# Moving the feed-forward weight-block sums from GpSimd to the Vector engine, under one shared semaphore

A Trainium2 kernel in raw Bass, reviewed for correctness before it was run.

## The reference

~~~python
import math
import jax, jax.numpy as jnp
from jax import lax
import numpy as np
D_MODEL = 1024
BATCH = 1
SEQ = 512
DEPTH = 4
DEC_BATCH = 8
DEC_SEQ = 1
PAST_LEN = 256
PAGE_SIZE = 128
N_MIXERS = 3
POOL_WINDOWS = (2, 4, 8, 16)
N_POOL_GROUPS = len(POOL_WINDOWS)
POOL_GROUP = D_MODEL // N_POOL_GROUPS
POOL_HIST = max(POOL_WINDOWS) - 1
CONV_WIDTH = 31
CONV_HIST = CONV_WIDTH - 1
N_HEADS = 8
HEAD_DIM = D_MODEL // N_HEADS
QK_DIM = HEAD_DIM // 2
D_FF = -(-8 * D_MODEL // (3 * 256)) * 256
QBLOCK = 128
NORM_EPS = 1e-6
MASK_VALUE = -1e30
N_POOL_LAYERS = len(range(0, DEPTH, N_MIXERS))
N_CONV_LAYERS = len(range(1, DEPTH, N_MIXERS))
N_ATTN_LAYERS = len(range(2, DEPTH, N_MIXERS))
kernel_name = "pool_conv_diffattn_hybrid_step"
def rmsnorm(x, g):
    xf = x.astype(jnp.float32)
    y = xf * lax.rsqrt(jnp.mean(xf * xf, axis=-1, keepdims=True) + NORM_EPS)
    return (y * g.astype(jnp.float32)).astype(x.dtype)
def layernorm(x, g, b):
    xf = x.astype(jnp.float32)
    mu = jnp.mean(xf, axis=-1, keepdims=True)
    xc = xf - mu
    y = xc * lax.rsqrt(jnp.mean(xc * xc, axis=-1, keepdims=True) + NORM_EPS)
    return (y * g.astype(jnp.float32) + b.astype(jnp.float32)).astype(x.dtype)
def alibi_slopes():
    return jnp.exp2(-8.0 * jnp.arange(1, N_HEADS + 1, dtype=jnp.float32) / N_HEADS)
def pool_mix(u, n_hist, w, scale):
    B, L, D = u.shape
    T = L - n_hist
    uf = u.astype(jnp.float32)
    cs = jnp.concatenate([jnp.zeros((B, 1, D), jnp.float32), jnp.cumsum(uf, axis=1)], axis=1)
    hi = np.arange(n_hist + 1, L + 1)
    diffs = []
    for g, win in enumerate(POOL_WINDOWS):
        lo = np.maximum(hi - win, 0)
        cnt = (hi - lo).astype(np.float32)
        sl = slice(g * POOL_GROUP, (g + 1) * POOL_GROUP)
        mean = (cs[:, hi, sl] - cs[:, lo, sl]) / cnt[None, :, None]
        diffs.append(mean - uf[:, n_hist:, sl])
    d = jnp.stack(diffs, axis=2)
    y = jnp.einsum('btgc,gcd->btgd', d, w.astype(jnp.float32)).reshape(B, T, D)
    return (y * scale.astype(jnp.float32)).astype(u.dtype)
def conv_module(h, hist, w_in, b_in, dw, dw_b, ln_g, ln_b, w_out, b_out):
    a = h @ w_in + b_in
    glu = a[..., :D_MODEL] * jax.nn.sigmoid(a[..., D_MODEL:])
    full = jnp.concatenate([hist, glu], axis=1)
    c = lax.conv_general_dilated(full, dw[:, None, :], window_strides=(1,), padding='VALID',
                                 dimension_numbers=('NWC', 'WIO', 'NWC'),
                                 feature_group_count=D_MODEL) + dw_b
    c = jax.nn.silu(layernorm(c, ln_g, ln_b))
    y = c @ w_out + b_out
    return y, full[:, -CONV_HIST:]
def swiglu(h, w_gate, w_up, w_down):
    return (jax.nn.silu(h @ w_gate) * (h @ w_up)) @ w_down
def diff_project(h, w_qkv, q_norm, k_norm):
    B, T, _ = h.shape
    q, k, v = jnp.split(h @ w_qkv, 3, axis=-1)
    q = rmsnorm(q.reshape(B, T, N_HEADS, 2, QK_DIM), q_norm)
    k = rmsnorm(k.reshape(B, T, N_HEADS, 2, QK_DIM), k_norm)
    v = v.reshape(B, T, N_HEADS, HEAD_DIM)
    return q, k, v
def diff_core(q, k, v, q_pos, k_pos, lam):
    s = jnp.einsum('bqhcd,bkhcd->bhcqk', q, k).astype(jnp.float32) * (QK_DIM ** -0.5)
    dist = (q_pos[:, None] - k_pos[None, :]).astype(jnp.float32)
    s = s - alibi_slopes()[None, :, None, None, None] * dist
    s = jnp.where(dist >= 0, s, MASK_VALUE)
    p = jax.nn.softmax(s, axis=-1)
    a = p[:, :, 0] - lam * p[:, :, 1]
    return jnp.einsum('bhqk,bkhd->bqhd', a.astype(v.dtype), v)
def diff_output(o, subln, w_o, lambda_init):
    B, T = o.shape[:2]
    o = rmsnorm(o, subln) * (1.0 - lambda_init)
    return o.reshape(B, T, D_MODEL) @ w_o
def setup_inputs(seed: int = 0) -> dict:
    key = jax.random.key(seed)
    ks = iter(jax.random.split(key, 40))
    f32 = jnp.float32
    def nrm(shape, scale):
        return jax.random.normal(next(ks), shape, f32) * scale
    n_pages = PAST_LEN // PAGE_SIZE
    n_used = DEC_BATCH * n_pages
    n_phys = n_used + n_used // 4
    perm = jax.random.permutation(next(ks), n_phys)
    page_table = perm[:n_used].reshape(DEC_BATCH, n_pages).astype(jnp.int32)
    return {
        "x_prompt": nrm((BATCH, SEQ, D_MODEL), 1.0),
        "x_sample": nrm((DEC_BATCH, DEC_SEQ, D_MODEL), 1.0),
        "state_pool": nrm((N_POOL_LAYERS, DEC_BATCH, POOL_HIST, D_MODEL), 1.0),
        "state_conv": nrm((N_CONV_LAYERS, DEC_BATCH, CONV_HIST, D_MODEL), 0.5),
        "cache_k": nrm((N_ATTN_LAYERS, n_phys, PAGE_SIZE, N_HEADS, 2, QK_DIM), 1.0),
        "cache_v": nrm((N_ATTN_LAYERS, n_phys, PAGE_SIZE, N_HEADS, HEAD_DIM), 1.0),
        "page_table": page_table,
        "norm_mix": 1.0 + nrm((DEPTH, D_MODEL), 0.05),
        "norm_ffn": 1.0 + nrm((DEPTH, D_MODEL), 0.05),
        "pool_w": nrm((N_POOL_LAYERS, N_POOL_GROUPS, POOL_GROUP, POOL_GROUP), POOL_GROUP ** -0.5),
        "pool_scale": 1.0 + nrm((N_POOL_LAYERS, D_MODEL), 0.1),
        "conv_w_in": nrm((N_CONV_LAYERS, D_MODEL, 2 * D_MODEL), D_MODEL ** -0.5),
        "conv_b_in": nrm((N_CONV_LAYERS, 2 * D_MODEL), 0.01),
        "conv_dw": nrm((N_CONV_LAYERS, CONV_WIDTH, D_MODEL), CONV_WIDTH ** -0.5),
        "conv_dw_b": nrm((N_CONV_LAYERS, D_MODEL), 0.01),
        "conv_ln_g": 1.0 + nrm((N_CONV_LAYERS, D_MODEL), 0.05),
        "conv_ln_b": nrm((N_CONV_LAYERS, D_MODEL), 0.01),
        "conv_w_out": nrm((N_CONV_LAYERS, D_MODEL, D_MODEL), D_MODEL ** -0.5),
        "conv_b_out": nrm((N_CONV_LAYERS, D_MODEL), 0.01),
        "attn_w_qkv": nrm((N_ATTN_LAYERS, D_MODEL, 3 * D_MODEL), D_MODEL ** -0.5),
        "attn_q_norm": 1.0 + nrm((N_ATTN_LAYERS, QK_DIM), 0.05),
        "attn_k_norm": 1.0 + nrm((N_ATTN_LAYERS, QK_DIM), 0.05),
        "attn_lq1": nrm((N_ATTN_LAYERS, QK_DIM), 0.1),
        "attn_lk1": nrm((N_ATTN_LAYERS, QK_DIM), 0.1),
        "attn_lq2": nrm((N_ATTN_LAYERS, QK_DIM), 0.1),
        "attn_lk2": nrm((N_ATTN_LAYERS, QK_DIM), 0.1),
        "attn_subln": 1.0 + nrm((N_ATTN_LAYERS, HEAD_DIM), 0.05),
        "attn_w_o": nrm((N_ATTN_LAYERS, D_MODEL, D_MODEL), D_MODEL ** -0.5),
        "ffn_w_gate": nrm((DEPTH, D_MODEL, D_FF), D_MODEL ** -0.5),
        "ffn_w_up": nrm((DEPTH, D_MODEL, D_FF), D_MODEL ** -0.5),
        "ffn_w_down": nrm((DEPTH, D_FF, D_MODEL), D_FF ** -0.5),
    }
def reference(x_prompt, x_sample, state_pool, state_conv, cache_k, cache_v, page_table,
              norm_mix, norm_ffn, pool_w, pool_scale,
              conv_w_in, conv_b_in, conv_dw, conv_dw_b, conv_ln_g, conv_ln_b, conv_w_out, conv_b_out,
              attn_w_qkv, attn_q_norm, attn_k_norm, attn_lq1, attn_lk1, attn_lq2, attn_lk2,
              attn_subln, attn_w_o, ffn_w_gate, ffn_w_up, ffn_w_down):
    xp, xs = x_prompt, x_sample
    Bp, Tp, _ = xp.shape
    Bs, Ts, _ = xs.shape
    past = page_table.shape[1] * PAGE_SIZE
    pool_p, pool_s, conv_p, conv_s = [], [], [], []
    kp_rows, vp_rows, ks_rows, vs_rows = [], [], [], []
    ia = ib = ic = 0
    for i in range(DEPTH):
        kind = i % N_MIXERS
        hp = rmsnorm(xp, norm_mix[i])
        hs = rmsnorm(xs, norm_mix[i])
        if kind == 0:
            yp = pool_mix(hp, 0, pool_w[ia], pool_scale[ia])
            full_s = jnp.concatenate([state_pool[ia], hs], axis=1)
            ys = pool_mix(full_s, POOL_HIST, pool_w[ia], pool_scale[ia])
            pool_p.append(hp[:, -POOL_HIST:])
            pool_s.append(full_s[:, -POOL_HIST:])
            ia += 1
        elif kind == 1:
            cargs = (conv_w_in[ib], conv_b_in[ib], conv_dw[ib], conv_dw_b[ib],
                     conv_ln_g[ib], conv_ln_b[ib], conv_w_out[ib], conv_b_out[ib])
            yp, hist_p = conv_module(hp, jnp.zeros((Bp, CONV_HIST, D_MODEL), hp.dtype), *cargs)
            ys, hist_s = conv_module(hs, state_conv[ib], *cargs)
            conv_p.append(hist_p)
            conv_s.append(hist_s)
            ib += 1
        else:
            lambda_init = 0.8 - 0.6 * math.exp(-0.3 * i)
            lam = (jnp.exp(jnp.sum(attn_lq1[ic].astype(jnp.float32) * attn_lk1[ic].astype(jnp.float32)))
                   - jnp.exp(jnp.sum(attn_lq2[ic].astype(jnp.float32) * attn_lk2[ic].astype(jnp.float32)))
                   + lambda_init)
            q, k, v = diff_project(hp, attn_w_qkv[ic], attn_q_norm[ic], attn_k_norm[ic])
            nb = Tp // QBLOCK
            qb = q.reshape(Bp, nb, QBLOCK, N_HEADS, 2, QK_DIM).transpose(1, 0, 2, 3, 4, 5)
            posb = jnp.arange(Tp).reshape(nb, QBLOCK)
            kpos = jnp.arange(Tp)
            ob = lax.map(lambda a: diff_core(a[0], k, v, a[1], kpos, lam), (qb, posb))
            o = ob.transpose(1, 0, 2, 3, 4).reshape(Bp, Tp, N_HEADS, HEAD_DIM)
            yp = diff_output(o, attn_subln[ic], attn_w_o[ic], lambda_init)
            kp_rows.append(k)
            vp_rows.append(v)
            qn, kn, vn = diff_project(hs, attn_w_qkv[ic], attn_q_norm[ic], attn_k_norm[ic])
            k_past = cache_k[ic][page_table].reshape(Bs, past, N_HEADS, 2, QK_DIM)
            v_past = cache_v[ic][page_table].reshape(Bs, past, N_HEADS, HEAD_DIM)
            k_all = jnp.concatenate([k_past, kn.astype(k_past.dtype)], axis=1)
            v_all = jnp.concatenate([v_past, vn.astype(v_past.dtype)], axis=1)
            os_ = diff_core(qn, k_all, v_all, past + jnp.arange(Ts), jnp.arange(past + Ts), lam)
            ys = diff_output(os_, attn_subln[ic], attn_w_o[ic], lambda_init)
            ks_rows.append(kn)
            vs_rows.append(vn)
            ic += 1
        xp = xp + yp
        xs = xs + ys
        xp = xp + swiglu(rmsnorm(xp, norm_ffn[i]), ffn_w_gate[i], ffn_w_up[i], ffn_w_down[i])
        xs = xs + swiglu(rmsnorm(xs, norm_ffn[i]), ffn_w_gate[i], ffn_w_up[i], ffn_w_down[i])
    return (xp, xs, jnp.stack(pool_p), jnp.stack(pool_s), jnp.stack(conv_p), jnp.stack(conv_s),
            jnp.stack(kp_rows), jnp.stack(vp_rows), jnp.stack(ks_rows), jnp.stack(vs_rows))
_drawn_inputs = setup_inputs
def setup_inputs(seed=0):
    import zlib
    import numpy as np
    out = dict(_drawn_inputs(seed))
    spreads = {}
    factors = {'conv_b_in': 5.381,
     'conv_dw_b': 5.619,
     'conv_ln_b': 8.0,
     'conv_b_out': 6.76,
     'attn_q_norm': 3.366,
     'attn_lq1': 4.852,
     'attn_lk1': 200.0,
     'attn_lq2': 61.032,
     'attn_lk2': 64.0,
     'attn_subln': 3.813}
    for name, (base, spread) in spreads.items():
        noise = np.random.default_rng([zlib.crc32(name.encode()), seed]).standard_normal(out[name].shape)
        drawn = base * np.exp(spread * noise) if base else spread * noise
        out[name] = __import__('jax').numpy.asarray(drawn.astype(out[name].dtype))
    for name, factor in factors.items():
        out[name] = (out[name] * factor).astype(out[name].dtype)
    return out
~~~

## The kernel before

This version passed the check below.

Parts that the change does not touch are left out, as marked.

~~~python
import math
from contextlib import ExitStack
import numpy as np
import concourse.bass as bass
from concourse import mybir
F32 = mybir.dt.float32
F32R = mybir.dt.float32r
I32 = mybir.dt.int32
ALU = mybir.AluOpType
ACT = mybir.ActivationFunctionType
AX = mybir.AxisListType
P = 128
D = 1024
KT = D // P
SEQ, DEC = 512, 8
T = SEQ + DEC
HALF = T // 2
FF = 2816
FT = FF // P
HEADS, QK = 8, 64
PAST, PAGE = 256, 128
WINDOWS = (2, 4, 8, 16)
HIST_P, HIST_C, TAPS = 15, 30, 31
EPS = 1e-6
LAMBDA_INIT = 0.8 - 0.6 * math.exp(-0.3 * 2)
SCALE = QK ** -0.5
TAIL_P = HIST_P + DEC
TAIL_C = HIST_C + DEC
FH = 11
PLAIN = 4
PAIRS_OF = (range(0, FH - PLAIN), range(FH - PLAIN, 2 * FH - PLAIN))
PAIRS = 2 * FH - PLAIN
LOADS, DOWN, DOWN_M = [], [], []
# ... lines 34 to 41 left out
FFN_UNITS, FFN_TILES = _u, _m
UNIT_LOAD = {at_[1]: l for l, at_ in enumerate(LOADS) if at_[0] == "unit"}
PAIR_LOAD = {at_[1]: l for l, at_ in enumerate(LOADS) if at_[0] == "pair" and at_[2] == 0}
ORDER = [("pool0", 2, 8), ("ffn0", FFN_UNITS, FFN_TILES), ("conv_in", 16, 16), ("conv_out", 8, 8),
         ("ffn1", FFN_UNITS, FFN_TILES), ("qkv", 24, 24), ("w_o", 8, 8),
         ("ffn2", FFN_UNITS, FFN_TILES), ("pool1", 2, 8), ("ffn3", FFN_UNITS, FFN_TILES)]
UNIT, TILE = {}, {}
# ... lines 49 to 52 left out
UNITS = _u
V_MIX, V_FFN, V_PSCALE, V_BIN, V_DWB, V_LNG, V_LNB, V_BOUT, V_DW, V_QN, V_KN, V_SUB = (
    0, 32, 64, 80, 96, 104, 112, 120, 128, 376, 377, 378)
C_ID, C_BLK, C_DIST, C_POS, C_SEL, C_HALF, C_DIAG = 0, 128, 256, 768, 1024, 1056, 1058
N_CONST = C_DIAG + 32
BAND = P + max(WINDOWS)
B_MAIN, B_EDGE, B_HIST, B_SMP, B_OWN = 0, 4 * BAND, 4 * BAND + 64, 4 * BAND + 96, 4 * BAND + 104
N_BAND = B_OWN + KT
SS, ROOT, RSTD = 0, 5, 10
def sample_row(b, h=0):
    return 32 * (b % 4) + HEADS * (b // 4) + h
KEY_BANKS = DEC * HEADS // 2
TURN_BANK = (0, 1, 2, 0, 1, 2, 3, 1)
def key_takes(n):
    return n // 3 + 1 if n % 3 == 2 else 2 * (n // 3) + n % 3 + 1
class At:
# ... lines 69 to 73 left out
    def v(self):
        return self.start if self.i is None else self.i * self.step + self.start
    def slot(self, depth):
        assert self.step % depth == 0
        return self.start % depth
    def turn(self, depth):
        assert self.step % depth == 0
        return At(self.start // depth, self.step // depth, self.i)
def raw_of(n):
# ... lines 83 to 87 left out
    return n + off
def raw_of_pair(layer, j):
    return At(UNIT[f"ffn{layer}"] + (len(LOADS) - FFN_UNITS) * layer + PAIR_LOAD[j])
def at(start, step, i):
# ... lines 92 to 96 left out
XIN = {1: 0, 2: 1, 3: 2, 4: 3, 5: 4, 7: 5}
PIECES = (((0, 0), (P, 1)), ((0, 2),), ((0, 3),))
MIX = {"pool0": 0, "conv": 9, "attn": 17, "pool1": 26}
VEC_LOADS = (8, 7)
DVE_TILES, POOL_TILES, PE_TILES = (1, 3), (0, 2), (4, 5, 6, 7)
SHIFTS, ROUNDS = 4, 8
ZW = SEQ + SHIFTS * (ROUNDS - 1)
TAPS_IN_LOOP = (0, 4, 10, 17, 23, 30, 46, 62)
PRODUCTS_IN_LOOP = (4, 12, 20, 28, 36, 44, 56, 62)
BY_SP = 8
DIAGONALS_AT = (1, 6, 11, 20)
STORED = {"pool0": 2, "conv": 4, "attn": 4 + 2 * HEADS, "pool1": 6 + 2 * HEADS, "end": 4 + 2 * HEADS + 2 * KT}
# ... lines 109 to 135 left out
def trunk_step(nc, x_prompt, x_sample, state_pool, state_conv, cache_k, cache_v, page_table,
# ... lines 137 to 143 left out
    with ctx:
# ... lines 145 to 165 left out
        sq = fixed("sq", [P, 2, T])
        raw = fixed("raw", [P, 4, 1024])
        w_hi = [fixed(f"w_hi{s}", [P, 1024], F32R) for s in range(2)]
        w_lo = [fixed(f"w_lo{s}", [P, 1024], F32R) for s in range(2)]
# ... lines 170 to 213 left out
        take = overlay(stage_at)
        w_sum = take("w_sum", [P, 4, 512])
        begun = [take(f"begun{n}", [P, HALF]) for n in range(3)]
        with_t1 = take("with_t1", [P, HALF])
# ... lines 218 to 251 left out
        POOL_IN = ((x_rows, xs_rows, hist_rows, band_c, stage), (x_turned, xs_l, hist_l, band_l, rows_l))
# ... lines 253 to 305 left out
        R = P
# ... lines 307 to 321 left out
        k_place = v_page[0:2] + in_xin[0:2] + in_mix
        w_o_slot = raw_of(At(UNIT["w_o"])).slot(4)
        assert w_o_slot <= 2
        in_raw = raw[:, w_o_slot:w_o_slot + 2, :]
        v_place = [in_xin[2], v_page[0], v_page[1], v_page[2], in_raw, v_page[3], in_xin[0], in_xin[1]]
        y_sb = nc.alloc_sbuf_tensor_at("y_sb", [P, KT, SEQ + P], F32, offset=xin_at)
        acc = nc.alloc_psum_tensor("acc", [P, 4, 512], F32)
        pair = nc.alloc_psum_tensor("pair", [P, 2, 512], F32)
        bank6 = nc.alloc_psum_tensor("bank6", [P, 512], F32)
        bank7 = nc.alloc_psum_tensor("bank7", [P, 512], F32)
        bank = [bank6, bank7]
        def sem(name):
            return ctx.enter_context(nc.semaphore(name))
        landed = [sem(f"landed{s}") for s in range(4)]
        split_hi, split_lo = sem("split_hi"), sem("split_lo")
        units_done = sem("units_done")
# ... lines 338 to 345 left out
        ident_in, lam_in, hist_in = sem("ident_in"), sem("lam_in"), sem("hist_in")
        rows_in = [sem(f"rows_in{s}") for s in range(5)]
        gains_in = [sem(f"gains_in{q}") for q in range(2)]
        consts_in, bands_in, ss_ready, root_ready = sem("consts_in"), sem("bands_in"), sem("ss_ready"), sem("root_ready")
        band_act, band_dve, band_full = sem("band_act"), sem("band_dve"), sem("band_full")
        hist_done = sem("hist_done")
        smp_full, smp_ready, state_ready = sem("smp_full"), sem("smp_ready"), sem("state_ready")
        ready0 = sem("ready0")
        stored, moved, last_stored = sem("stored"), sem("moved"), sem("last_stored")
        act_seq, dve_seq, pool_seq = sem("act_seq"), sem("dve_seq"), sem("pool_seq")
        mix_hi_ok, mix_lo_ok = sem("mix_hi_ok"), sem("mix_lo_ok")
        glu_ready, gate_ready = sem("glu_ready"), sem("gate_ready")
        conv_dve_ready, conv_pe_ready, conv_s_ready = sem("conv_dve_ready"), sem("conv_pe_ready"), sem("conv_s_ready")
        prod_ready, prod_added = sem("prod_ready"), sem("prod_added")
        glu_in_act = sem("glu_in_act")
        taps_ready, taps_in, glu_in = sem("taps_ready"), sem("taps_in"), [sem(f"glu_in{n}") for n in range(2)]
        conv_summed, csq_added = sem("conv_summed"), sem("csq_added")
        diag_ready, tile_stacked = sem("diag_ready"), sem("tile_stacked")
        cmean, cent, csq, cvar, crstd, cnorm, cact = (
            sem(n) for n in ("cmean", "cent", "csq", "cvar", "crstd", "cnorm", "cact"))
        nsq_ready, nrm_ready, nrm_ln, nrm_exp = sem("nsq_ready"), sem("nrm_ready"), sem("nrm_ln"), sem("nrm_exp")
        qkn_ready, t_ready, t_taken = sem("qkn_ready"), sem("t_ready"), sem("t_taken")
        qk_ready, s_taken, max_ready, exp_done, a_ready, at_ready, at_taken, pv_done = (
            sem(n) for n in ("qk_ready", "s_taken", "max_ready", "exp_done", "a_ready", "at_ready", "at_taken", "pv_done"))
        bias_ready, o_taken, osq_done, oss_done, saved_s = (
            sem(n) for n in ("bias_ready", "o_taken", "osq_done", "oss_done", "saved_s"))
        rows_stored = [sem(f"rows_stored{s}") for s in range(2)]
        kpage_in = [sem(f"kpage_in{s}") for s in range(DEC)]
        vpage_in = [sem(f"vpage_in{s}") for s in range(DEC)]
        keys_turned, keys_act, keys_dve, keys_scored, dec_zeroed, factors_ok, weighted = (
            sem(n) for n in ("keys_turned", "keys_act", "keys_dve", "keys_scored", "dec_zeroed", "factors_ok", "weighted"))
        s_rows_full, dec_max_ok, dec_exp_ok, select_ok, a_dec_full, a_cols_ok = (
            sem(n) for n in ("s_rows_full", "dec_max_ok", "dec_exp_ok", "select_ok", "a_dec_full", "a_cols_ok"))
        rows_s_full, rows_s_taken, os_in_ok, os_sq_ok, os_scaled, os_back = (
            sem(n) for n in ("rows_s_full", "rows_s_taken", "os_in_ok", "os_sq_ok", "os_scaled", "os_back"))
        roots_in, roots_ok, o_scaled, o_back, lam_sums, lam_exps = (
            sem(n) for n in ("roots_in", "roots_ok", "o_scaled", "o_back", "lam_sums", "lam_exps"))
        block = ctx.enter_context(nc.Block())
        blk_hi, blk_lo, blk_done = sem("blk_hi"), sem("blk_lo"), sem("blk_done")
        w_summed_pool, w_summed_dve = sem("w_summed_pool"), sem("w_summed_dve")
        x_scaled, x_summed = sem("x_scaled"), sem("x_summed")
        xs_hi_ok, xs_lo_ok = sem("xs_hi_ok"), sem("xs_lo_ok")
        begun_ok, joined = sem("begun_ok"), sem("joined")
        XS = ((xn0, xn0_hi, xn0_lo, slice(0, 4)), (xn0, xn0_hi, xn0_lo, slice(4, 8)), (xt, xt_hi, xt_lo, 1),
              (xt, xt_hi, xt_lo, 0), (xt, xt_hi, xt_lo, 2))
        XS = [(own[:, k], hi[:, k], lo[:, k]) for own, hi, lo, k in XS]
        XS += [(xn1[:, 4:8], late_hi[:, 1], late_lo[:, 1]), (xt3[:], late_hi[:, 0], late_lo[:, 0])]
        X_SUMMED = (0, 0, 2, 1, 4, 0, 3)
        X_READ = (1, 3, 3, 2, 4, 0, 3)
        BLOCK_W = [(t[:, 0, :], t[:, 1, :]) for t in (block0, block1, block2)]
        BLOCK_W += [(w_hi[b // 2][:, b % 2 * 512:b % 2 * 512 + 512], w_lo[b // 2][:, b % 2 * 512:b % 2 * 512 + 512]) for b in range(4)]
        EARLY_W = [(t[:, 0, :], t[:, 1, :]) for t in early]
        W_SUM = (None, None, 1, 0, 2, 3, None)
        def block_bank(J, b):
            return (pair[:, J % 2, 0:HALF], bank6[:, 0:HALF], None, acc[:, 2, 0:HALF], None, acc[:, 3, 0:HALF], None)[b if b % 2 else 0]
        def block_w(j, b):
            return EARLY_W[b - 1] if j == 0 and b in (1, 2) else BLOCK_W[b]
        def block_of(b, q):
            if b < 2:
                return raw[:, q.slot(4), 512 * b:512 * b + 512]
            if b == 6:
                return raw[:, (q + 1).slot(4), 512:1024]
            return w_sum[:, W_SUM[b], :]
        def smp_bank(q):
            return acc[:, 1, :] if q else bank7[:]
        def halves(t):
            return t.rearrange("p (h c) -> p h c", h=2)
        TP = {"start": 0, "conv": 12, "pool1": 18, "end": 34}
        @block.sync
        def _(sp):
            def into_raw(slot, src, cols):
                sp.dma_start(raw[:, slot, 0:cols].rearrange("p (k c) -> p k c", c=src.shape[-1]), src).then_inc(landed[slot], 16)
            def load(n, src, cols=1024):
                if n.start >= 4:
                    sp.wait_ge(split_lo, n.start - 3)
                into_raw(raw_of(n).slot(4), src, cols)
            def tiles(w, k0, k1, col):
                return w[k0 * P:k1 * P, col].rearrange("(k p) c -> p k c", p=P)
            def load_pool(q):
                for u in range(2):
                    load(At(UNIT[f"pool{q}"] + u), pool_w[q, 2 * u:2 * u + 2].rearrange("g (k p) c -> p (g k) c", p=P))
            def load_ffn(layer):
# ... lines 428 to 434 left out
                for l, (kind, n, g) in enumerate(LOADS):
# ... lines 436 to 439 left out
                    else:
                        sp.wait_ge(blk_lo, 7 * (PAIRS * layer + n4 + 1))
                    if kind == "pair":
                        src = gate_up(g, PLAIN + n)
# ... lines 444 to 523 left out
            load_ffn(2)
            sp.wait_ge(blk_done, 7 * 3 * PAIRS)
            sp.dma_start(band_l[:], shape_constants[:, N_CONST:N_CONST + N_BAND]).then_inc(bands_in, 16)
            sp.dma_start(hist_l[:], state_pool[1].rearrange("b j d -> (b j) d")).then_inc(hist_in, 16)
# ... lines 528 to 539 left out
        def _(pe):
            def half_products(m, h, w_tile, s, k_hi, k_lo, start, stop):
                b = 2 * m.slot(2) + h
                for t, (w, v) in enumerate(((w_hi[s], k_hi), (w_hi[s], k_lo), (w_lo[s], k_hi))):
                    last = pe.matmul(acc[:, b, 0:HALF], w[:, w_tile * P:(w_tile + 1) * P],
# ... lines 545 to 551 left out
            def unit(n, m, hi, lo, k0=0, k1=KT, kn_=KT, before=None):
# ... lines 553 to 555 left out
                for k in range(k0, k1):
                    if before is not None:
                        before(k)
                    last = tile_products(m, k - k0, n.slot(2), hi[:, k, :], lo[:, k, :], k == 0, k == kn_ - 1)
                last.then_inc(units_done, 1)
            def means(r):
# ... lines 562 to 595 left out
            def pool(q):
# ... lines 597 to 615 left out
                def group(g):
# ... lines 617 to 619 left out
                    for mt in range(2):
# ... lines 621 to 625 left out
                        for k in range(2):
                            last = tile_products(m, ((g % 2) * 2 + k) * 2 + mt, n.slot(2),
                                                 mix_hi[:, 2 * g + k, :], mix_lo[:, 2 * g + k, :], k == 0, k == 1)
                        last.then_inc(units_done if (g % 2, mt) == (1, 1) else tile_done, 1)
# ... lines 630 to 698 left out
            def ffn(layer):
# ... lines 700 to 703 left out
                def block(J, b):
                    pe.wait_ge(blk_lo, 7 * J + b + 1)
                    pe.wait_ge(xs_lo_ok, 7 * layer + b + 1)
                    hi, lo = block_w(J - PAIRS * layer, b)
                    _, x_hi, x_lo = XS[b]
                    for k in range(4):
# ... lines 710 to 714 left out
                def seven_blocks(j, tiles_done):
                    J = PAIRS * layer + j
# ... lines 717 to 775 left out
            def conv_mixer():
# ... lines 777 to 847 left out
                for k in range(KT + 2):
                    for i, t in ((0, k), (1, k - 2)):
                        if 0 <= t < KT:
# ... lines 851 to 860 left out
                            else:
                                last = tile_products(At(m0 + i), t, At(u + i).slot(2), mix_hi[:, t, :], mix_lo[:, t, :], t == 0, t == KT - 1)
                            if t == KT - 1:
                                last.then_inc(units_done, 1)
                for i in range(2, KT):
                    unit(At(u + i), At(m0 + i), mix_hi, mix_lo)
            def attention():
# ... lines 868 to 1054 left out
                def half_unit(i, h):
                    n, m = At(UNIT["w_o"] + i), At(TILE["w_o"] + i)
                    for k in range(KT):
# ... lines 1058 to 1060 left out
                        if (i, h) == (0, 0) and k >= 6:
                            pe.wait_ge(mix_lo_ok, MIX["attn"] + k + 1)
                        last = half_products(m, h, k, n.slot(2), mix_hi[:, k, :], mix_lo[:, k, :], k == 0, k == KT - 1)
                    return last
                pe.wait_ge(split_lo, UNIT["w_o"] + 2)
# ... lines 1066 to 1091 left out
        def _(act):
# ... lines 1093 to 1097 left out
            def split(n, cols=1024):
                q = raw_of(n)
                act.wait_ge(landed[q.slot(4)], (q.turn(4).v + 1) * 16)
                if n.start >= 2:
                    act.wait_ge(units_done, (n + -1).v)
                act.activation(w_hi[n.slot(2)][:, 0:cols], raw[:, q.slot(4), 0:cols], ACT.Copy).then_inc(split_hi, 1)
            def squares(r, m, c):
                if r > 1 or m.start >= 2:
# ... lines 1106 to 1186 left out
                high(6)
                high(7)
                if q == 0:
                    take_tile(8, 6, bank6[:])
                    take_tile(9, 7, bank7[:])
                    take_batch(10, vec[:, P:2 * P], bank6[:, 0:P])
                    take_batch(11, vec[:, 2 * P:379], bank7[:, 0:123])
                next_tile(4)
                next_tile(5)
                high_next(6)
                high_next(7)
                squares(r, At(6), 6)
                split(At(u + 3))
                squares(r, At(7), 7)
            def take_tile(n, k, src):
                take_batch(n, x[:, k, 0:SEQ], src)
            def ffn(layer):
                u, m0, r = UNIT[f"ffn{layer}"], TILE[f"ffn{layer}"], 2 * layer + 1
                token_scale(r)
                if layer == 0:
                    act.wait_ge(lam_sums, 2)
                    act.activation(lam_tmp[:, QK:QK + 2], lam_tmp[:, QK:QK + 2], ACT.Exp).then_inc(lam_exps, 1)
                if layer == 2:
                    act.wait_ge(stored, 16 * STORED["attn"])
                if layer % 3 == 0:
                    act.wait_ge(state_ready, 2 * (layer // 3) + 2)
                def x_high(b):
                    act.wait_ge(x_scaled, layer + 1)
                    if X_SUMMED[b]:
                        act.wait_ge(x_summed, 4 * layer + X_SUMMED[b])
                    own, hi, _ = XS[b]
                    act.activation(hi, own, ACT.Copy).then_inc(xs_hi_ok, 1)
                def high(j, b):
                    q, J = raw_of_pair(layer, j), PAIRS * layer + j
                    if b < 2:
                        act.wait_ge(landed[q.slot(4)], (q.turn(4).v + 1) * 16)
                    elif b == 6:
                        act.wait_ge(landed[(q + 1).slot(4)], ((q + 1).turn(4).v + 1) * 16)
                    else:
                        act.wait_ge(w_summed_dve if b in (2, 5) else w_summed_pool, 2 * J + (1 if b < 4 else 2))
                    act.activation(block_w(j, b)[0], block_of(b, q), ACT.Copy).then_inc(blk_hi, 1)
                def h_high(f):
                    act.wait_ge(h_ready, FT * layer + f + 1)
                    act.activation(h_hi[:, f % FH, :], h2[:], ACT.Copy).then_inc(h_hi_ok, 1)
                for c in range(PLAIN):
                    n, f = At(u + 2 * c), FT * layer + c
                    if c + 1 < PLAIN:
                        split(n + 2)
                    else:
                        for b in range(3):
                            high(0, b)
                    act.wait_ge(evacuated, m0 + 2 * c + 1)
                    act.activation(silu2[:], gate_n[:], ACT.Silu).then_inc(sg_ready, 1)
                    if c + 1 < PLAIN:
                        split(n + 3)
                    else:
                        for b in (3, 4):
                            high(0, b)
                        x_high(4)
                        act.wait_ge(units_done, u + 2 * PLAIN)
                        for b in (5, 6):
                            x_high(b)
                            high(0, b)
                    h_high(c)
                    for b in ((), (0,), (1, 2, 3), ())[c]:
                        x_high(b)
                def join(j, ahead, last):
                    J, f = PAIRS * layer + j, PLAIN + j
                    for b in range(7):
                        if b == 3:
                            act.wait_ge(joined, 4 * J + 1)
                            act.activation(silu2[:, 0:HALF], silu2[:, 0:HALF], ACT.Silu)
                        if b == 6:
                            act.wait_ge(joined, 4 * J + 4)
                            act.activation(silu2[:, HALF:T], silu2[:, HALF:T], ACT.Silu).then_inc(sg_ready, 1)
                        act.wait_ge(blk_done, 7 * J + b + 1)
                        if b in (0, 2, 4):
                            if J:
                                act.wait_ge(joined, 4 * J - 3 + b // 2)
# ... lines 1266 to 1538 left out
        def _(dve):
# ... lines 1540 to 1544 left out
            def split(n, cols=1024):
                dve.wait_ge(split_hi, (n + 1).v)
                if n.start >= 2:
                    dve.wait_ge(units_done, (n + -1).v)
                dve.tensor_tensor(w_lo[n.slot(2)][:, 0:cols], raw[:, raw_of(n).slot(4), 0:cols],
                                  w_hi[n.slot(2)][:, 0:cols].bitcast(F32), ALU.subtract).then_inc(split_lo, 1)
            def accumulator(m):
                b = 2 * m.slot(2)
                return acc[:, b:b + 2, 0:HALF]
            def next_low(xi, m, gain):
                dve.wait_ge(xin_hi_ok, m.v + (8 * xi + 1))
                g = vec[:, gain + m.start:gain + m.start + 1] if m.i is None else vec[:, bass.ds((m + gain).v, 1)]
                dve.scalar_tensor_tensor(tile_of(xin_lo, m), tile_of(x, m), g, tile_of(xin_hi, m).bitcast(F32),
                                         ALU.mult, ALU.subtract).then_inc(xin_lo_ok, 1)
            def pool(q):
                u, m0, mix = UNIT[f"pool{q}"], TILE[f"pool{q}"], MIX[f"pool{q}"]
                gain = V_MIX + 24 * q
                band = POOL_IN[q][3]
                def low(m):
                    dve.wait_ge(mix_hi_ok, mix + m + 1 + (m > 1))
                    dve.scalar_tensor_tensor(mix_lo[:, m, 0:SEQ], pair[:, m % 2, :], vec[:, gain + m:gain + m + 1],
                                             mix_hi[:, m, 0:SEQ].bitcast(F32), ALU.mult, ALU.subtract).then_inc(mix_lo_ok, 1)
                def update(m):
                    if m % 4 == 3:
# ... lines 1569 to 1621 left out
                dve.wait_ge(mix_hi_ok, mix + 3)
                dve.tensor_tensor(mix_lo[:, :, SEQ:T], smp_diff[:], mix_hi[:, :, SEQ:T].bitcast(F32), ALU.subtract)\
                   .then_inc(mix_lo_ok, 1)
                low(2)
# ... lines 1626 to 1646 left out
                low_next(2)
                low_next(3)
                update(6)
                update(7)
                for m in range(4, KT):
                    low_next(m)
                split(At(u + 3))
                if q == 0:
                    dve.wait_ge(rows_in[4], 16)
                    state_rows(0)
            def lambdas():
                dve.wait_ge(lam_exps, 1)
                step(dve.tensor_tensor(neg_lam[:], lam_tmp[:, QK + 1:QK + 2], lam_tmp[:, QK:QK + 1], ALU.subtract))
                step(dve.tensor_scalar(neg_lam[:], neg_lam[:], -LAMBDA_INIT, None, ALU.add))
                step(dve.tensor_scalar(sub_gain[:], vec[:, V_SUB:V_SUB + 1], 1.0 - LAMBDA_INIT, None, ALU.mult))
                dve.wait_ge(consts_in, 16)
                step(dve.scalar_tensor_tensor(half_sign[:], const[:, C_HALF + 1:C_HALF + 2], neg_lam[:], const[:, C_HALF:C_HALF + 1],
                                              ALU.mult, ALU.add))
            def ffn(layer):
                u, m0, r = UNIT[f"ffn{layer}"], TILE[f"ffn{layer}"], 2 * layer + 1
                dve.wait_ge(rstd_ready, r + 1)
                if layer == 2:
                    dve.wait_ge(stored, 16 * STORED["attn"])
                if layer % 3 == 0:
                    dve.wait_ge(state_ready, 2 * (layer // 3) + 2)
                def scaled(k):
                    g = vec[:, V_FFN + 8 * layer + k:V_FFN + 8 * layer + k + 1]
                    for h, to in enumerate((xn0, xn1)):
                        cols = slice(h * HALF, (h + 1) * HALF)
                        last = dve.scalar_tensor_tensor(to[:, k, :], x[:, k, cols], g, rstd[:, cols], ALU.mult, ALU.mult)
                    return last
                def x_low(b):
                    dve.wait_ge(xs_hi_ok, 7 * layer + b + 1)
                    if X_READ[b]:
                        dve.wait_ge(x_summed, 4 * layer + X_READ[b])
                    own, hi, lo = XS[b]
                    dve.tensor_tensor(lo, own, hi.bitcast(F32), ALU.subtract).then_inc(xs_lo_ok, 1)
                def w_sum_2(j):
                    q, J = raw_of_pair(layer, j), PAIRS * layer + j
                    dve.wait_ge(landed[q.slot(4)], (q.turn(4).v + 1) * 16)
                    dve.wait_ge(w_summed_pool, 2 * J + 1)
                    dve.tensor_tensor(w_sum[:, 1, :], w_sum[:, 0, :], raw[:, q.slot(4), 0:512], ALU.subtract).then_inc(w_summed_dve, 1)
                def w_sum_4(j):
                    q, J = raw_of_pair(layer, j), PAIRS * layer + j
                    dve.wait_ge(w_summed_dve, 2 * J + 1)
                    dve.tensor_tensor(w_sum[:, 3, :], raw[:, q.slot(4), 512:1024], w_sum[:, 1, :], ALU.subtract).then_inc(w_summed_dve, 1)
                def low(j, b):
                    dve.wait_ge(blk_hi, 7 * (PAIRS * layer + j) + b + 1)
                    hi, lo = block_w(j, b)
                    dve.tensor_tensor(lo, block_of(b, raw_of_pair(layer, j)), hi.bitcast(F32), ALU.subtract).then_inc(blk_lo, 1)
                def h_low(f):
                    dve.wait_ge(h_hi_ok, FT * layer + f + 1)
                    dve.tensor_tensor(h_lo[:, f % FH, :], h2[:], h_hi[:, f % FH, :].bitcast(F32), ALU.subtract).then_inc(h_lo_ok, 1)
                for c in range(PLAIN):
                    n, f = At(u + 2 * c), FT * layer + c
                    if c + 1 == PLAIN:
                        w_sum_2(0)
                        w_sum_4(0)
                    dve.wait_ge(units_done, n.start + 1)
                    if c:
                        dve.wait_ge(sg_ready, f)
                    dve.tensor_tensor(halves(gate_n[:]), accumulator(At(0)), halves(rstd[:]), ALU.mult).then_inc(evacuated, 1)
                    if c + 1 < PLAIN:
                        split(n + 2)
                    else:
                        for b in range(4):
                            low(0, b)
                    if c == 0:
                        for k in range(4):
                            scaled(k)
                    dve.wait_ge(units_done, n.start + 2)
                    dve.tensor_tensor(halves(up2[:]), accumulator(At(1)), halves(rstd[:]), ALU.mult).then_inc(evacuated, 1)
                    if c + 1 == PLAIN:
                        low(0, 4)
                        x_low(4)
                        for b in (5, 6):
                            x_low(b)
                            low(0, b)
                        w_sum_2(1)
                    dve.wait_ge(sg_ready, f + 1)
                    dve.wait_ge(evacuated, m0 + 2 * c + 2)
                    dve.tensor_tensor(h2[:], up2[:], silu2[:], ALU.mult).then_inc(h_ready, 1)
                    if c + 1 < PLAIN:
                        split(n + 3)
                    h_low(c)
                    if c == 0:
                        for k in range(4, KT):
                            last = scaled(k)
                        last.then_inc(x_scaled, 1)
                    for b in ((), (0,), (1, 2, 3), ())[c]:
                        x_low(b)
                def join(j, ahead, last):
                    J, f = PAIRS * layer + j, PLAIN + j
                    gate_0, only_t1, gate_1 = (block_bank(J, b) for b in (1, 3, 5))
                    for b in range(7):
# ... lines 1742 to 1825 left out
            def conv_mixer():
# ... lines 1827 to 1894 left out
                for k in range(KT):
                    dve.tensor_tensor(halves(conv[:, k, :]), halves(conv[:, k, :]), acc[:, 0:2, 0:HALF], ALU.subtract).then_inc(cent, 1)
                dve.wait_ge(crstd, 1)
                for j in range(KT + 2):
                    if j < KT:
                        dve.tensor_tensor(glu[:, j, 0:T], conv[:, j, :], sq[:, 0, :], ALU.mult).then_inc(cnorm, 1)
                    if j >= 2:
                        k = j - 2
                        dve.wait_ge(mix_hi_ok, MIX["conv"] + k + 1)
                        dve.tensor_tensor(mix_lo[:, k, :], conv[:, k, :], mix_hi[:, k, :].bitcast(F32), ALU.subtract).then_inc(mix_lo_ok, 1)
                u = UNIT["conv_out"]
                for i in range(KT):
# ... lines 1907 to 1911 left out
            def attention():
# ... lines 1913 to 2030 left out
                def head_low(h):
                    dve.wait_ge(mix_hi_ok, MIX["attn"] + 1 + h)
                    dve.scalar_tensor_tensor(mix_lo[:, h, 0:SEQ], acc[:, TURN_BANK[h], :], sub_gain[:], mix_hi[:, h, 0:SEQ].bitcast(F32),
                                             ALU.mult, ALU.subtract).then_inc(mix_lo_ok, 1)
                dve.wait_ge(roots_ok, 1)
                factors(o_tmp[:, 2, :], o_tmp[:, 0, :], o_tmp[:, 1, :], o_max[:].rearrange(flat))
# ... lines 2037 to 2073 left out
                for t in range(2):
                    here = slice(SEQ + 4 * t, SEQ + 4 * t + 4)
                    ins = dve.scalar_tensor_tensor(mix_lo[:, :, here],
                                                   bank7[:, 0:R].rearrange("p (g u h) -> p u h g", g=4, u=4)[:, t], sub_gain[:],
                                                   mix_hi[:, :, here].bitcast(F32), ALU.mult, ALU.subtract)
                ins.then_inc(mix_lo_ok, 1)
                u = UNIT["w_o"]
# ... lines 2081 to 2094 left out
        def _(pool_e):
# ... lines 2096 to 2117 left out
                pool_e.wait_ge(state_ready, 2 * q + 2)
                pool_e.dma_start(pool_state_p[q, 0], out[P - HIST_P:P, :]).then_inc(stored, 16)
                pool_e.dma_start(pool_state_s[q, :, HIST_P - 1, :], out[0:DEC, :]).then_inc(stored, 16)
            def store_stage(b, hist, states_p, states_s):
                pool_e.wait_ge(tp_taken, b)
                pool_e.dma_start(states_p, stage[0:hist, :]).then_inc(stored, 16)
                pool_e.dma_start(states_s, stage[hist:hist + DEC, :]).then_inc(stored, 16)
            pool_e.memset(avg[:], 1.0 / D).then_inc(ready0, 1)
            pool_e.memset(eps[:], EPS).then_inc(ready0, 1)
            for rows_s in (ks, vs):
                step(pool_e.memset(rows_s[:], 0.0))
            row = [0]
            def rows(src):
                n = src.shape[0]
                r = row[0]
                while n:
                    t, p0 = divmod(r, P)
                    k = min(n, P - p0)
                    pool_e.dma_start(vec_rows[p0:p0 + k, t, :], src[src.shape[0] - n:src.shape[0] - n + k, :])\
                          .then_inc(vecs_in[t > 0], 16)
                    r, n = r + k, n - k
                row[0] = r
            for src in (norm_mix, norm_ffn, pool_scale, conv_b_in, conv_dw_b, conv_ln_g, conv_ln_b, conv_b_out,
                        conv_dw[0]):
                rows(src.rearrange("l (k p) -> (l k) p", p=P))
            for j, src in enumerate((attn_q_norm, attn_k_norm)):
                for c in range(2):
                    pool_e.dma_start(vec_rows[120 + j:121 + j, 2, c * QK:(c + 1) * QK], src).then_inc(vecs_in[1], 16)
            pool_e.dma_start(vec_rows[122:123, 2, :], attn_subln).then_inc(vecs_in[1], 16)
            for j, src in enumerate((attn_lq1, attn_lk1, attn_lq2, attn_lk2)):
                pool_e.dma_start(lam_rows[:, j, :], src[0].partition_broadcast(P)).then_inc(lam_in, 16)
            def ffn(layer):
                pool_e.wait_ge(x_scaled, layer + 1)
                pool_e.wait_ge(stored, 16 * STORED[("pool0", "conv", "attn", "pool1")[layer]])
                for to, a, b, made in ((xt[:, 0], xn1[:, 0:4], xn0[:, 0:4], 0), (xt[:, 1], xn1[:, 4:8], xt[:, 0], 1),
                                 (xt3[:], xn0[:, 4:8], xt[:, 1], 2), (xt[:, 2], xn1[:, 4:8], xn1[:, 0:4], 0)):
                    if made:
                        pool_e.wait_ge(x_summed, 4 * layer + made)
                    pool_e.tensor_tensor(to, a, b, ALU.subtract).then_inc(x_summed, 1)
                for j in range(PAIRS):
                    q, J = raw_of_pair(layer, j), PAIRS * layer + j
                    gate, up = (raw[:, (q + g).slot(4), :] for g in range(2))
                    pool_e.wait_ge(landed[(q + 1).slot(4)], ((q + 1).turn(4).v + 1) * 16)
                    if J:
                        pool_e.wait_ge(blk_lo, 7 * J - 3)
                    pool_e.tensor_tensor(w_sum[:, 0, :], up[:, 0:512], up[:, 512:1024], ALU.add).then_inc(w_summed_pool, 1)
                    pool_e.wait_ge(landed[q.slot(4)], (q.turn(4).v + 1) * 16)
                    if J:
                        pool_e.wait_ge(blk_lo, 7 * J - 2)
                    pool_e.tensor_tensor(w_sum[:, 2, :], gate[:, 0:512], up[:, 0:512], ALU.subtract).then_inc(w_summed_pool, 1)
            for q in range(2):
                if q:
                    state_rows(1)
                add_squares(6 * q + 1)
                if q == 0:
                    state_rows(0)
                ffn(3 * q)
                if q:
                    break
                add_squares(2)
                def diagonals(j):
                    pool_e.tensor_tensor(diag_z[j % 3][:], const[:, C_DIAG:C_DIAG + 32].unsqueeze(1).unsqueeze(1).to_broadcast([P, ROUNDS, 4, 32]),
                                         taps_z[:, :, :, j].rearrange("p c r -> p r c").unsqueeze(3).to_broadcast([P, ROUNDS, 4, 32]),
                                         ALU.mult).then_inc(diag_ready, 1)
                pool_e.wait_ge(consts_in, 16)
                for t, i in enumerate(POOL_TILES):
                    out = conv[:, i, 0:SEQ]
                    for w in range(1, TAPS):
                        p = (TAPS - 1) * t + w - 1
                        if t == 1 and w in DIAGONALS_AT:
                            j = DIAGONALS_AT.index(w)
                            if j == 0:
                                pool_e.wait_ge(taps_in, 256)
                            if j == 3:
                                pool_e.wait_ge(tile_stacked, 1)
                            diagonals(j)
                        pool_e.wait_ge(prod_ready, TAPS * t + w + 1)
                        if w > 1:
                            pool_e.wait_ge(prod_added, p)
                        pool_e.tensor_tensor(out, out, prod_p[:, p % 3, :], ALU.add).then_inc(prod_added, 1)
                for k in (2, 4):
                    pool_e.wait_ge(csq, k + 1)
                    pool_e.tensor_tensor(glu[:, k, 0:T], glu[:, k - 1, 0:T], glu[:, k, 0:T], ALU.add).then_inc(csq_added, 1)
                store_stage(TP["conv"] + 6, HIST_C, conv_state_p[0, 0], conv_state_s[0, :, HIST_C - 1, :])
                add_squares(3)
                ffn(1)
                add_squares(4)
                k_out = k_rows_p[0, 0].rearrange("(b p) h c d -> p b h (c d)", p=P)
                v_out = v_rows_p[0, 0].rearrange("(b p) h d -> p b h d", p=P)
# ... lines 2207 to 2259 left out
OUTPUTS = (("y_prompt", (1, SEQ, D)), ("y_sample", (DEC, 1, D)),
# ... lines 2261 to 2264 left out
INPUTS = ("x_prompt", "x_sample", "state_pool", "state_conv", "cache_k", "cache_v", "page_table",
# ... lines 2266 to 2269 left out
def kernel(**inputs):
# ... lines 2271 to 2274 left out
    for name in INPUTS:
        a = np.ascontiguousarray(inputs[name])
        arrays[f"in_{name}"] = a
        args.append(nc.dram_tensor(f"in_{name}", a.shape, mybir.dt.from_np(a.dtype), kind="ExternalInput").ap())
    arrays["in_shape_constants"] = constants()
    args.append(nc.dram_tensor("in_shape_constants", (P, N_CONST + N_BAND), F32, kind="ExternalInput").ap())
    for name, shape in OUTPUTS:
        args.append(nc.dram_tensor(f"out_{name}", shape, F32, kind="ExternalOutput").ap())
# ... lines 2283 to 2286 left out
~~~

## The change

The seven-block matrix products in the feed-forward layers need four sums of weight quarters per gate/up pair. Two were formed on GpSimd and two on the Vector engine, with a semaphore hand-over between them for each pair. The change forms all four on the Vector engine inside `w_sum_2` and `w_sum_4`. They are counted on a single semaphore `w_summed`, four increments per pair, and the GpSimd pair loop with its waits is dropped.

~~~diff
--- before.py
+++ after.py
@@ -381,10 +381,9 @@
         roots_in, roots_ok, o_scaled, o_back, lam_sums, lam_exps = (
             sem(n) for n in ("roots_in", "roots_ok", "o_scaled", "o_back", "lam_sums", "lam_exps"))
         block = ctx.enter_context(nc.Block())
         blk_hi, blk_lo, blk_done = sem("blk_hi"), sem("blk_lo"), sem("blk_done")
-        w_summed_pool, w_summed_dve = sem("w_summed_pool"), sem("w_summed_dve")
-        x_scaled, x_summed = sem("x_scaled"), sem("x_summed")
+        w_summed, x_scaled, x_summed = sem("w_summed"), sem("x_scaled"), sem("x_summed")
         xs_hi_ok, xs_lo_ok = sem("xs_hi_ok"), sem("xs_lo_ok")
         begun_ok, joined = sem("begun_ok"), sem("joined")
         XS = ((xn0, xn0_hi, xn0_lo, slice(0, 4)), (xn0, xn0_hi, xn0_lo, slice(4, 8)), (xt, xt_hi, xt_lo, 1),
               (xt, xt_hi, xt_lo, 0), (xt, xt_hi, xt_lo, 2))
@@ -1222,9 +1221,9 @@
                         act.wait_ge(landed[q.slot(4)], (q.turn(4).v + 1) * 16)
                     elif b == 6:
                         act.wait_ge(landed[(q + 1).slot(4)], ((q + 1).turn(4).v + 1) * 16)
                     else:
-                        act.wait_ge(w_summed_dve if b in (2, 5) else w_summed_pool, 2 * J + (1 if b < 4 else 2))
+                        act.wait_ge(w_summed, 4 * J + (3, 1, 2, 4)[b - 2])
                     act.activation(block_w(j, b)[0], block_of(b, q), ACT.Copy).then_inc(blk_hi, 1)
                 def h_high(f):
                     act.wait_ge(h_ready, FT * layer + f + 1)
                     act.activation(h_hi[:, f % FH, :], h2[:], ACT.Copy).then_inc(h_hi_ok, 1)
@@ -1682,15 +1681,19 @@
                     own, hi, lo = XS[b]
                     dve.tensor_tensor(lo, own, hi.bitcast(F32), ALU.subtract).then_inc(xs_lo_ok, 1)
                 def w_sum_2(j):
                     q, J = raw_of_pair(layer, j), PAIRS * layer + j
-                    dve.wait_ge(landed[q.slot(4)], (q.turn(4).v + 1) * 16)
-                    dve.wait_ge(w_summed_pool, 2 * J + 1)
-                    dve.tensor_tensor(w_sum[:, 1, :], w_sum[:, 0, :], raw[:, q.slot(4), 0:512], ALU.subtract).then_inc(w_summed_dve, 1)
+                    gate, up = (raw[:, (q + g).slot(4), :] for g in range(2))
+                    for g in range(2):
+                        dve.wait_ge(landed[(q + g).slot(4)], ((q + g).turn(4).v + 1) * 16)
+                    dve.tensor_tensor(w_sum[:, 0, :], up[:, 0:512], up[:, 512:1024], ALU.add).then_inc(w_summed, 1)
+                    dve.tensor_tensor(w_sum[:, 2, :], gate[:, 0:512], up[:, 0:512], ALU.subtract).then_inc(w_summed, 1)
+                    dve.wait_ge(w_summed, 4 * J + 1)
+                    dve.tensor_tensor(w_sum[:, 1, :], w_sum[:, 0, :], gate[:, 0:512], ALU.subtract).then_inc(w_summed, 1)
                 def w_sum_4(j):
                     q, J = raw_of_pair(layer, j), PAIRS * layer + j
-                    dve.wait_ge(w_summed_dve, 2 * J + 1)
-                    dve.tensor_tensor(w_sum[:, 3, :], raw[:, q.slot(4), 512:1024], w_sum[:, 1, :], ALU.subtract).then_inc(w_summed_dve, 1)
+                    dve.wait_ge(w_summed, 4 * J + 3)
+                    dve.tensor_tensor(w_sum[:, 3, :], raw[:, q.slot(4), 512:1024], w_sum[:, 1, :], ALU.subtract).then_inc(w_summed, 1)
                 def low(j, b):
                     dve.wait_ge(blk_hi, 7 * (PAIRS * layer + j) + b + 1)
                     hi, lo = block_w(j, b)
                     dve.tensor_tensor(lo, block_of(b, raw_of_pair(layer, j)), hi.bitcast(F32), ALU.subtract).then_inc(blk_lo, 1)
@@ -2153,19 +2156,8 @@
                                  (xt3[:], xn0[:, 4:8], xt[:, 1], 2), (xt[:, 2], xn1[:, 4:8], xn1[:, 0:4], 0)):
                     if made:
                         pool_e.wait_ge(x_summed, 4 * layer + made)
                     pool_e.tensor_tensor(to, a, b, ALU.subtract).then_inc(x_summed, 1)
-                for j in range(PAIRS):
-                    q, J = raw_of_pair(layer, j), PAIRS * layer + j
-                    gate, up = (raw[:, (q + g).slot(4), :] for g in range(2))
-                    pool_e.wait_ge(landed[(q + 1).slot(4)], ((q + 1).turn(4).v + 1) * 16)
-                    if J:
-                        pool_e.wait_ge(blk_lo, 7 * J - 3)
-                    pool_e.tensor_tensor(w_sum[:, 0, :], up[:, 0:512], up[:, 512:1024], ALU.add).then_inc(w_summed_pool, 1)
-                    pool_e.wait_ge(landed[q.slot(4)], (q.turn(4).v + 1) * 16)
-                    if J:
-                        pool_e.wait_ge(blk_lo, 7 * J - 2)
-                    pool_e.tensor_tensor(w_sum[:, 2, :], gate[:, 0:512], up[:, 0:512], ALU.subtract).then_inc(w_summed_pool, 1)
             for q in range(2):
                 if q:
                     state_rows(1)
                 add_squares(6 * q + 1)
~~~

## The check

The check is the build for the chip, then a run in the instruction-level simulator with its race detector on. The run must end, and the outputs must be finite and agree with the reference within bounds. The ways it can end:

A. it passes
B. a data race: two accesses to the same memory (SBUF, PSUM or DRAM) that nothing orders, a PSUM bank conflict among them
C. a semaphore race: a wait that different increments can meet, or an increment or clear that is not ordered with a wait and can change what the wait sees
D. deadlock or hang: instructions wait on each other for ever, whether the build finds the cycle, the simulator stops, or the run times out
E. NaN or inf turns up in an output or on the way
F. wrong values: finite, but they differ from the reference by more than the check allows
G. a read of memory that was never written or still holds another tile's data, or an access out of bounds
H. the build refuses the kernel: no space, an operand or instruction that the hardware rules do not allow, or a check of the builder such as low-precision accumulation
I. the chip stops the program with an error

## The review, before the run

**Counts on `w_summed`.** Per pair J, DVE increments in program order: slot 0 gives 4J+1, slot 2 gives 4J+2, slot 1 gives 4J+3, slot 3 gives 4J+4. `W_SUM = (None, None, 1, 0, 2, 3, None)` maps b=2,3,4,5 to slots 1,0,2,3. ACT therefore needs +3, +1, +2, +4, which is `(3, 1, 2, 4)[b - 2]`. Every increment comes from one in-order engine, so no wait can be met by the wrong one. The last value is 4·72 = 288, below the 504 that `blk_lo` reaches.

**Read after write on DVE.**
- Slot 1 reads slot 0 after `dve.wait_ge(w_summed, 4 * J + 1)`.
- Slot 3 reads slot 1 after `4 * J + 3`.
- `low(j, 3)` and `low(j, 4)` read slots 0 and 2 after `blk_hi`. ACT raises `blk_hi` only after its own `w_summed` wait. Safe.

**Weights landed.** The new loop waits on `landed` for both gate and up before any read. DVE already waited for gate itself, and for up through `w_summed_pool`. No new blocking edge appears, and two `blk_lo` edges disappear, so no new deadlock.

**Raw slots reused by SP.** The pair branch in `load_ffn` waits on `blk_lo`. All new raw reads precede the `low` of blocks 4 and 5 of the same pair. This matches the earlier protection.

**Stage overlay, first pair of a layer.** `w_sum` is taken from `overlay(stage_at)`, and `stage` is read by store DMAs. GpSimd used to wait on `stored` before touching `w_sum`. In `ffn`, DVE waits on `stored` itself only for layer 2.
- `w_sum_2(0)` runs at c=3, after `x_low(0)` at c=1 and `x_low(1..3)` at c=2.
- With `X_READ = (1, 3, 3, 2, ...)` these wait for `x_summed` up to 4·layer+3.
- GpSimd makes those increments only after its `stored` wait, so all four layers are ordered.

**Write after read on slots 0 and 2.** This place deserves the least trust. GpSimd waited for `blk_lo` at 7J-3 and 7J-2, meaning `low(j-1, 3)` and `low(j-1, 4)` were complete. The new code relies on DVE program order.
- ACT's read of a slot is covered if the matching `low` comes first, since `low` waits on `blk_hi`.
- For j=1 the order is visible: `w_sum_2(1)` follows `low(0, 6)`.
- For later pairs the call sits in unshown lines. The old version needed `w_summed_pool` at 2J+1, which needed `blk_lo` at 7J-3. A passing run therefore proves `w_sum_2(j)` already came after `low(j-1, 3)`, which closes slot 0 and, via `low(j-1, 2)`, slot 1.
- Slot 2 needs `low(j-1, 4)` first, and the old waits do not prove that. A call between blocks 3 and 4 would overwrite slot 2 under ACT's `high(j-1, 4)`. The first-pair code puts the call after block 6, so the same placement in `join` is likely.
- A later write behind an earlier read on the same in-order engine should count as ordered.

**GpSimd running ahead.** After its four x sums in layers 0 and 1 it reaches `add_squares(2)` or `add_squares(4)` earlier. Those should wait on ACT's squares, which come late in the layer. `state_rows(1)` waits on `state_ready`. Stage DMAs come after such gates.

**Names.** Every visible use of the two removed semaphores is rewritten. A use left in unshown code would stop the build.

**Numerics and shapes.** The fp32 operations and the 512-column slices are the same. All operands are in SBUF, so either engine may run them.

Chances: A 78%, B 11%, C 1%, D 3%, E 1%, F 3%, G 1%, H 2%, I 0%.

Forecast: A

## The result

The version failed with a data race.

~~~text
RaceCondition: Single-core race (core 0)
WRITE(w_sum_94) without proper synchronization with prior op READ(w_sum_94) which is DVE instruction #96, but this WRITE is only synchronized with DVE instructions through #92.
Prior Instruction I-22944 : DVE TensorTensor wait:S[blk_hi]>=4 out=[dt.float32r@w_lo0_59_set:[[1024, 128], [1, 512]]] in=[dt.float32@w_sum_94_set:[[2048, 128], [1, 512]], dt.float32@w_hi0_57_set:[[1024, 128], [1, 512]]] op=AluOpType.subtract  update:S[blk_lo]++1
Current Instruction I-22963 : DVE TensorTensor wait:S[landed1]>=64 out=[dt.float32@w_sum_94_set:[[2048, 128], [1, 512]]] in=[dt.float32@raw_56_set+1024:[[4096, 128], [1, 512]], dt.float32@raw_56_set+1536:[[4096, 128], [1, 512]]] op=AluOpType.add  update:S[w_summed]++1
~~~

## The repair

A later version passed the same check. Against the failing version:

~~~diff
--- before.py
+++ after.py
@@ -1679,25 +1679,29 @@
                     if X_READ[b]:
                         dve.wait_ge(x_summed, 4 * layer + X_READ[b])
                     own, hi, lo = XS[b]
                     dve.tensor_tensor(lo, own, hi.bitcast(F32), ALU.subtract).then_inc(xs_lo_ok, 1)
                 def w_sum_2(j):
                     q, J = raw_of_pair(layer, j), PAIRS * layer + j
                     gate, up = (raw[:, (q + g).slot(4), :] for g in range(2))
                     for g in range(2):
                         dve.wait_ge(landed[(q + g).slot(4)], ((q + g).turn(4).v + 1) * 16)
+                    if J:
+                        dve.wait_ge(blk_lo, 7 * J - 2)
                     dve.tensor_tensor(w_sum[:, 0, :], up[:, 0:512], up[:, 512:1024], ALU.add).then_inc(w_summed, 1)
                     dve.tensor_tensor(w_sum[:, 2, :], gate[:, 0:512], up[:, 0:512], ALU.subtract).then_inc(w_summed, 1)
                     dve.wait_ge(w_summed, 4 * J + 1)
                     dve.tensor_tensor(w_sum[:, 1, :], w_sum[:, 0, :], gate[:, 0:512], ALU.subtract).then_inc(w_summed, 1)
                 def w_sum_4(j):
                     q, J = raw_of_pair(layer, j), PAIRS * layer + j
                     dve.wait_ge(w_summed, 4 * J + 3)
+                    if J:
+                        dve.wait_ge(blk_lo, 7 * J - 1)
                     dve.tensor_tensor(w_sum[:, 3, :], raw[:, q.slot(4), 512:1024], w_sum[:, 1, :], ALU.subtract).then_inc(w_summed, 1)
                 def low(j, b):
                     dve.wait_ge(blk_hi, 7 * (PAIRS * layer + j) + b + 1)
                     hi, lo = block_w(j, b)
                     dve.tensor_tensor(lo, block_of(b, raw_of_pair(layer, j)), hi.bitcast(F32), ALU.subtract).then_inc(blk_lo, 1)
                 def h_low(f):
                     dve.wait_ge(h_hi_ok, FT * layer + f + 1)
                     dve.tensor_tensor(h_lo[:, f % FH, :], h2[:], h_hi[:, f % FH, :].bitcast(F32), ALU.subtract).then_inc(h_lo_ok, 1)
                 for c in range(PLAIN):
~~~

## Which parts matter

Each of these was run through the same check:

- only the part of the repair at lines 1688 to 1688 (from `dve.tensor_tensor(w_sum[:, 0, :], up[:, 0:512], up[:, 512:1024], ALU.a`) of the failing version: passed the check
- only the part of the repair at lines 1695 to 1695 (from `dve.tensor_tensor(w_sum[:, 3, :], raw[:, q.slot(4), 512:1024], w_sum[:`) of the failing version: failed with a data race, as before

## Why

**The fault.** Slot 0 of `w_sum` is used again with no semaphore wait that orders its next write after its last read. The write is the first sum in the new `w_sum_2`:

`dve.tensor_tensor(w_sum[:, 0, :], up[:, 0:512], up[:, 512:1024], ALU.add).then_inc(w_summed, 1)`

The read is in `low(j, 3)`, because `W_SUM` sends block 3 to slot 0.

**Which trips.** The prior instruction waits for `blk_hi` at 4. In `low` that is `7 * 0 + 3 + 1`, so it is `low(0, 3)` of layer 0. Its output, the first half of `w_lo` 0, agrees with `BLOCK_W[3]`.

Counting on from I-22944 through the visible code at `c + 1 == PLAIN`:
- the `units_done` wait and the `up2` product: 22945 and 22946
- `low(0, 4)`: 22947 and 22948
- `x_low(4)` with two waits: 22949 to 22951
- `x_low(5)`: 22952 and 22953
- `low(0, 5)`: 22954 and 22955
- `x_low(6)` with two waits: 22956 to 22958
- `low(0, 6)`: 22959 and 22960
- `w_sum_2(1)`: two `landed` waits, then the add at 22963

That is the reported current instruction, the add of `w_sum_2(1)` with J = 1.

**Why nothing orders them.** The visible waits on this path name `units_done`, `blk_hi`, `xs_hi_ok`, `x_summed` and `landed`. The tool reports that together they reach only DVE #92. If the DVE numbers count engine instructions only, `low(0, 0)` to `low(0, 3)` are #93 to #96. #92 is then the `gate_n` product, which ACT awaits through `evacuated` before it goes on to `high(0, 3)`. No wait on this path asks for `blk_lo` at 4, the mark that `low(0, 3)` has finished.

**What the old version had.** GpSimd wrote slots 0 and 2 after `pool_e.wait_ge(blk_lo, 7 * J - 3)` and `7 * J - 2`. For J = 1 these are 4 and 5, the completions of `low(0, 3)` and `low(0, 4)`. The change deleted both waits with the GpSimd loop and put program order in their place. The checker does not take program order on DVE as proof that the earlier read has finished.

**The repair.** `dve.wait_ge(blk_lo, 7 * J - 2)` in `w_sum_2` removes the fault. In the lines shown only `low` raises `blk_lo`, in DVE order, so for J = 1 the value 5 means blocks 0 to 4 of the previous pair are done. That covers the readers of slots 0, 2 and 1 (blocks 3, 4 and 2). The wait is a true completion edge and restores the deleted order, so it cures the fault. Alone, it passed the check.

The second wait, `7 * J - 1` in `w_sum_4`, has nothing to do with this failure. Alone, it failed as before, and the version passes without it. A likely reason is that `w_sum_4` already waits for `w_summed` at `4 * J + 3`. For J = 1 that comes from a DVE write issued after `low(0, 5)`, the reader of slot 3.

**Not settled.** The tool stopped at slot 0. Slot 2, read by `low(0, 4)`, looks exposed in the same way, but no message names it. What orders slot 3 in later pairs lies in lines that are left out.

## On a chip

Harm on a chip looks unlikely in the reported trip. Seven Vector instructions stand between the read and the write, and the Trainium skill's page "VectorE: DVE Perf Modes" says that the next op waits for the pipe to empty unless it is not held, when it starts earlier, and that one intervening op removed the stale read-after-write it measured. That page measures no same-engine write after read like this one, so this is an inference and no run above shows it.

## The review in hindsight

The review put its finger on the right place, write after read on slots 0 and 2, and then closed it with a belief: "A later write behind an earlier read on the same in-order engine should count as ordered." No line of the kernel was quoted for that.

An earlier step had the program order right but concluded too much from it: "A passing run therefore proves `w_sum_2(j)` already came after `low(j-1, 3)`, which closes slot 0". The old chain from `blk_lo` at `7 * J - 3` through `w_summed_pool` was a semaphore edge. It showed program order and also supplied completion. The change kept the first and removed the second.

The evidence was visible for j = 1. The waits between `low(0, 3)` and `w_sum_2(1)` could be listed, and none names `blk_lo`. Elsewhere the kernel makes DVE wait on its own work: `dve.wait_ge(evacuated, m0 + 2 * c + 2)` before `h2`, and the new `dve.wait_ge(w_summed, 4 * J + 1)`. Those are reads after writes, but they show that the code does not take DVE program order as completion.

The counts on `w_summed`, the landed waits and the absence of a new deadlock edge were judged correctly. The doubt about slot 2 rested on placement in `join`, when the missing completion edge for slot 0 was already in view.

## What to carry to other kernels

When work moves from one engine to another, list every wait deleted with it and name the read or write each one protected. Becoming same-engine on the Vector engine does not replace such a wait: this checker reported a write after a read on one in-order engine because no semaphore showed that the read had finished. For each reused buffer, find the semaphore that each reader, or a later compute instruction of its engine, raises and check that the next writer waits for it, directly or through a chain (on the same engine an explicit drain serves too), with the numbers of the first reuse and of a later one filled in.
